# A change to a kernel

A Trainium2 kernel in raw Bass. Each change is traced through the code before it is run; then its result is given, and at the end why.

## The inputs

From the reference program:

~~~python
D_MODEL = 1024
BATCH = 1
SEQ = 1024
DEPTH = 1
DEC_BATCH = 8
DEC_SEQ = 8
PAST_LEN = 8192
PAGE_SIZE = 128
N_BRANCH = 4
W_BR = D_MODEL // 2
POOL_WINDOWS = (2, 4, 8, 16)
N_POOL_GROUPS = 4
POOL_GW = W_BR // N_POOL_GROUPS
POOL_PREV = max(POOL_WINDOWS) - 1
SCONV_K = 3
CCONV_K = 31
CHUNK = 128
N_SGU_GROUPS = 4
SGU_GW = W_BR // N_SGU_GROUPS
N_MEM = 256
N_XHEADS = 4
XHEAD_DIM = D_MODEL // N_XHEADS
D_FF = 4 * D_MODEL
EPS = 1e-6
SPLIT_POINTS = (W_BR, 2 * W_BR, 3 * W_BR, 4 * W_BR, 6 * W_BR, 8 * W_BR)
PROJ_W = 8 * W_BR + N_BRANCH * D_MODEL
kernel_name = 'gated_parallel_pool_conv_sgu_conformer_decoder_step'
~~~

The reference program's inputs, by name, type and shape:

~~~text
x_prompt: float32 [1, 1024, 1024]
x_sample: float32 [8, 8, 1024]
state_pool: float32 [1, 8, 15, 512]
state_sconv: float32 [1, 8, 2, 512]
state_cconv: float32 [1, 8, 30, 512]
cache_mem_k: float32 [1, 8, 256, 4, 256]
cache_mem_v: float32 [1, 8, 256, 4, 256]
mem_prompt: float32 [1, 256, 1024]
norm_mix_g: float32 [1, 1024]
w_in: float32 [1, 1024, 8192]
pool_w: float32 [1, 4, 128, 128]
pool_scale: float32 [1, 512]
sconv_w: float32 [1, 3, 512]
sgu_ln_g: float32 [1, 512]
sgu_ln_b: float32 [1, 512]
sgu_w: float32 [1, 4, 128, 128]
sgu_b: float32 [1, 4, 128]
cconv_w: float32 [1, 31, 512]
cconv_b: float32 [1, 512]
cconv_ln_g: float32 [1, 512]
cconv_ln_b: float32 [1, 512]
w_branch: float32 [1, 4, 512, 1024]
b_gate: float32 [1, 4, 1024]
w_mix_out: float32 [1, 1024, 1024]
norm_x_g: float32 [1, 1024]
norm_mem_g: float32 [1, 1024]
w_xq: float32 [1, 1024, 1024]
w_xk: float32 [1, 1024, 1024]
w_xv: float32 [1, 1024, 1024]
w_xo: float32 [1, 1024, 1024]
norm_ffn_g: float32 [1, 1024]
w_ff1: float32 [1, 1024, 4096]
w_ff2: float32 [1, 4096, 1024]
norm_f_g: float32 [1024]
~~~

## The kernel

This version passes the check below. Parts that the changes do not touch are left out, as marked.

~~~python
from contextlib import ExitStack
import concourse.bass as bass
from concourse import mybir
F32 = mybir.dt.float32
F32R = mybir.dt.float32r
ALU = mybir.AluOpType
ACT = mybir.ActivationFunctionType
AX_X = mybir.AxisListType.X
P = 128
D_MODEL = 1024
SEQ = 1024
DEC_B, DEC_L = 8, 8
N_SAMPLE = DEC_B * DEC_L
T = SEQ + N_SAMPLE
W_BR = 512
KT = D_MODEL // P
CT = W_BR // P
# ... lines 18 to 23 left out
POOL_H, SCONV_H, CCONV_H = 15, 2, 30
SCONV_K, CCONV_K = 3, 31
TOK_TILES = [(i * P, min(P, T - i * P)) for i in range(9)]
CW = 364
CHUNKS = [(0, CW), (CW, CW), (2 * CW, T - 2 * CW)]
TAIL = SEQ - 2 * CW
VA_CCW, VA_SCW, VA_PSC, VA_CCB, VA_LNG, VA_LNB, VA_SLG, VA_SLB, VA_N = 0, 31, 34, 35, 36, 37, 38, 39, 40
VB_MIX, VB_X, VB_FFN, VB_MEM, VB_GATE, VB_N = 0, 2, 4, 6, 8, 16
TILE = T * 4
REGION = KT * TILE
EXT_D = CCONV_H + SEQ + DEC_B * (CCONV_H + DEC_L)
EXT_A = POOL_H + SEQ + DEC_B * (POOL_H + DEC_L)
EXT_B = SCONV_H + SEQ + DEC_B * (SCONV_H + DEC_L)
IN_A, IN_BH, IN_BB, IN_BC, IN_CU, IN_CV, IN_DA, IN_DB, IN_G = 0, 4, 8, 12, 16, 20, 24, 28, 32
BRANCHES = [2, 0, 1, 3]
PHASE1 = ([("D", 0), ("D", 1)] + [("CV", g) for g in range(4)] +
          [("D", 2), ("K", 0), ("K", 1), ("D", 3), ("K", 2), ("D", 4), ("K", 3), ("D", 5), ("K", 4),
           ("D", 6), ("K", 5), ("D", 7), ("K", 6), ("K", 7)])
# ... lines 42 to 52 left out
N_OF = {step: N_P0 + 9 + n for n, step in enumerate(step for step in PHASE1 if step[0] != "K")}
N_CU = N_P0 + 9 + len(N_OF)
# ... lines 55 to 82 left out
assert sum(TAPS_D.values()) + sum(sum(t) for t in TAPS_CU) + sum(TAPS_A + TAPS_B) == CT * CCONV_K
# ... lines 84 to 94 left out
def _build(nc, a, o, scratch, ctx):
    base = nc.sbuf_base + (-nc.sbuf_base) % 32
    def at(name, shape, offset, dt=F32):
        return nc.alloc_sbuf_tensor_at(name, shape, dt, offset=base + offset)
    def S(name):
        return ctx.enter_context(nc.semaphore(name))
# ... lines 101 to 104 left out
    o_c = o_t + 3 * TILE
# ... lines 106 to 108 left out
    tmp = [at(f"tmp{i}", [P, T], o_t + i * TILE) for i in range(3)]
    ident = at("ident", [P, P], o_c)
    vec_b = at("vec_b", [P, VB_N * 4], o_c + 512)
    ones = at("ones", [P, 1], o_c + 768)
    assert o_c + 800 <= nc.sbuf_usable_end - base
    h_hi = at("h_hi", [P, KT, T], Q[0], F32R)
    h_lo = at("h_lo", [P, KT, T], Q[1], F32R)
    x_res = at("x_res", [P, KT, T], Q[0])
    xs_hi = at("xs_hi", [P, KT, T], Q[1], F32R)
    xs_lo = at("xs_lo", [P, KT, T], Q[2], F32R)
    merged = at("merged", [P, KT, T], Q[4])
    br_hi = [at(f"br_hi{i}", [P, CT, T], Q[3 - i], F32R) for i in range(2)]
    br_lo = [at(f"br_lo{i}", [P, CT, T], Q[3 - i] + CT * TILE, F32R) for i in range(2)]
    mv_hi = at("mv_hi", [P, KT, T], Q[3], F32R)
    mv_lo = at("mv_lo", [P, KT, T], Q[4], F32R)
    slots_d = at("slots_d", [P, 5, EXT_D], R1)
    xn = at("xn", [P, 2, 1024], R1)
    fbuf = at("fbuf", [P, 2, 1024], R1 + 8192)
    ws_raw = at("ws_raw", [P, HEADS, P], R1 + 16384)
    bd_raw = at("bd_raw", [N_SAMPLE, HEADS, N_SAMPLE], R1 + 18432)
    cc_raw = at("cc_raw", [120, 2, W_BR], R1 + 19456)
    pl_raw = at("pl_raw", [120, W_BR], R1 + 23552)
    oA = R1 + 27200
    xring = at("xring", [P, 4, 1024], oA)
    ext_a = at("ext_a", [P, 2, EXT_A], oA)
    sums = at("sums", [P, 2, EXT_A], oA + 9792)
    pooled = at("pooled", [P, T], oA + 19584)
    mem_hi = at("mem_hi", [P, KT, N_MEM], oA + 16384, F32R)
    mem_lo = at("mem_lo", [P, KT, N_MEM], oA + 24576, F32R)
    kv_out = at("kv_out", [P, MT, W_BR], oA + 12288)
    tail_d = at("tail_d", [N_SAMPLE, 2, W_BR], oA + 8192)
    tail_a = at("tail_a", [N_SAMPLE, 2, W_BR], oA + 23936)
    tail_b = at("tail_b", [N_SAMPLE, 2, W_BR], oA)
    v_out = at("v_out", [N_SAMPLE, W_BR], oA)
    oV = R1 + 59968
    v_tok = at("v_tok", [P, 9, W_BR], oV)
    b_h = at("b_h", [P, T], Q[4])
    ext_b = at("ext_b", [P, EXT_B], Q[4] + TILE)
# ... lines 147 to 152 stand in the diff
    st_pool = at("st_pool", [P, CT, 120], oK + 3072)
    st_sc = at("st_sc", [P, CT, 16], oK + 4992)
    vec_a = at("vec_a", [P, VA_N * 4], oK + 5248)
    pool_wt = at("pool_wt", [P, CT, P], oK + 5888)
    small = at("small", [P, 128], oK + 7936)
    assert oK + 8448 <= 5 * REGION
    sc_raw = at("sc_raw", [16, W_BR], o_t)
    vec_raw = at("vec_raw", [VA_N + VB_N, W_BR], o_t + 2048)
    ln_g = at("ln_g", [P, W_BR], o_t)
    ln_b = at("ln_b", [P, W_BR], o_t + 2048)
    bias_s = at("bias_s", [P, HEADS, P], o_t + TILE)
    tailbuf = at("tailbuf", [P, CT, CCONV_H + N_SAMPLE], o_t + TILE + 2048)
    ss = small[:, 0:11]
    bn = small[:, 16:70].rearrange("p (t s) -> p t s", t=9)
    bn_mv = small[:, 72:90].rearrange("p (t s) -> p t s", t=9)
    v_rstd = small[:, 91:100]
    inv_cnt = small[:, 104:119]
    kvring = at("kvring", [P, 4, MT * D_MODEL], Q[1])
    kt_hi = at("kt_hi", [P, KT, N_MEM], Q[1] + 32768, F32R)
    kt_lo = at("kt_lo", [P, KT, N_MEM], Q[1] + 40960, F32R)
    kt_s = at("kt_s", [P, 2, KT, N_MEM], Q[1] + 32768)
    v_hi = at("v_hi", [P, MT, D_MODEL], Q[1] + 49152, F32R)
    v_lo = at("v_lo", [P, MT, D_MODEL], Q[1] + 57344, F32R)
    ptm = at("ptm", [P, DEC_B, 2 * HEADS * N_SAMPLE], Q[1] + 49152)
    p_s = at("p_s", [N_SAMPLE, D_MODEL], Q[1] + 65536)
    pt_hi = [at(f"pt_hi{i}", [P, MT, 512], (o_t + TILE, Q[1])[i], F32R) for i in range(2)]
    pt_lo = [at(f"pt_lo{i}", [P, MT, 512], (o_t + 2 * TILE, Q[1] + 4096)[i], F32R) for i in range(2)]
    qm = [at(f"qm{i}", [P, KT * N_SAMPLE], o_t + TILE + (i // 2) * TILE + (i % 2) * 2048) for i in range(4)]
    probs = at("probs", [P, 4, N_MEM], o_t)
    sm = at("sm", [P, 60], o_t + 4096)
    y_tok = at("y_tok", [P, 9, D_MODEL], Q[1])
    gf = at("gf", [P, D_MODEL], Q[1] + 36864)
    junk = at("junk", [P, 2, D_MODEL], Q[1] + 40960)
    fst = at("fst", [P, 3, 9], Q[1] + 49152)
    PS = ctx.enter_context(nc.psum_tensor("PS", [P, 8, 512], F32))
    def pset(n):
        k = (n + (N_XO if n >= N_XO else 0)) % 2
        return PS[:, 3 * k:3 * k + 3, :]
    def accumulated(n, sems):
        return sems[n % 2], n // 2 + 1
    def y_bank(G):
        return PS[:, 6 + G, :] if G < 2 else pset(N_FF + 62)[:, 0, :]
    def flat(ap):
        return ap.rearrange("p a b -> p (a b)")
    def spans(ap):
        return [ap[:, 0:2 * CW].rearrange("p (c n) -> p c n", c=2), ap[:, 2 * CW:T]]
    def pspans(n):
        s = pset(n)
        return [s[:, 0:2, 0:CW], s[:, 2, 0:T - 2 * CW]]
    def pieces(ap):
        return [ap[:, 0:2 * CW].rearrange("p (c n) -> p c n", c=2), ap[:, 2 * CW:SEQ],
                ap[:, SEQ:T].rearrange("p (b l) -> p b l", b=DEC_B)]
    def ppieces(n):
        s = pset(n)
        return [s[:, 0:2, 0:CW], s[:, 2, 0:TAIL],
                s[:, 2, TAIL:TAIL + N_SAMPLE].rearrange("p (b l) -> p b l", b=DEC_B)]
    def epieces(ext, head):
        return [ext[:, head:head + 2 * CW].rearrange("p (c n) -> p c n", c=2), ext[:, head + 2 * CW:head + SEQ],
                eseq(ext, head, head)]
# ... lines 212 to 220 stand in the diff
    drained = [S("acc0_drained"), S("acc1_drained")]
# ... lines 222 to 227 stand in the diff
    def split_done(z, half=1):
        if Z_LANES <= z < S_GATE:
            return lane_split, z - Z_LANES + 1
        return w_split, 2 * pooled_slabs(z) + half + 1
    act_step, dve_step, pool_step = S("act_step"), S("dve_step"), S("pool_step")
    ident_ready, ones_ready, zeros_ready = S("ident_ready"), S("ones_ready"), S("zeros_ready")
    x_in = [S(f"x_in{i}") for i in range(4)]
    setup_in, maps_in, vec_in, bd_in, ws_masked = (S("setup_in"), S("maps_in"), S("vec_in"), S("bd_in"),
                                                    S("ws_masked"))
    sq_done, var_done, std_done, xn_ready = S("sq_done"), S("var_done"), S("std_done"), S("xn_ready")
    hhi_done, hlo_done = S("hhi_done"), S("hlo_done")
    late_in = S("late_in")
    outs = [S("ring_out0"), S("ring_out1")]
    ring_full = S("ring_full")
    state_out = S("state_out")
    v_var, v_std, v_norm = S("v_var"), S("v_std"), S("v_norm")
    v_rows_ready = S("v_rows_ready")
    sgu_out, conv_done = S("sgu_out"), S("conv_done")
    tails_ready, pool_in_ready = S("tails_ready"), S("pool_in_ready")
    kv_stored = S("kv_stored")
    dn_sum, dn_mean, dn_sq, dn_acc, dn_var, dn_std, dn_y, dn_out = (
        S("dn_sum"), S("dn_mean"), S("dn_sq"), S("dn_acc"), S("dn_var"), S("dn_std"), S("dn_y"), S("dn_out"))
    stage_in, br_hi_done, br_lo_done = S("stage_in"), S("br_hi_done"), S("br_lo_done")
    gated, mv_hi_done, mv_lo_done = S("gated"), S("mv_hi_done"), S("mv_lo_done")
    xres_in = [S(f"xres_in{i}") for i in range(4)]
    scaled, xs_hi_done, xs_lo_done, res_sq, sumsq = (
        S("scaled"), S("xs_hi_done"), S("xs_lo_done"), S("res_sq"), S("sumsq"))
    r_var, r_std, r_ready = S("r_var"), S("r_std"), S("r_ready")
    xs_used = S("xs_used")
    kv_in = [S(f"kv_in{i}") for i in range(4)]
    at_t, at_kh, at_kl, at_vh, at_vl = S("at_t"), S("at_kh"), S("at_kl"), S("at_vh"), S("at_vl")
    ks_a, ks_d, hid_hi = S("ks_a"), S("ks_d"), S("hid_hi")
    sc_ready, mx_ready, e_ready, rs_ready, p_ready, pt_ready, pt_hi_done, pt_lo_done, pv_ready, o_hi, o_lo = (
        S("sc_ready"), S("mx_ready"), S("e_ready"), S("rs_ready"), S("p_ready"), S("pt_ready"), S("pt_hi_done"),
        S("pt_lo_done"), S("pv_ready"), S("o_hi"), S("o_lo"))
# ... lines 263 to 309 left out
    def _(sp):
        def slab(z, src, i=None, per=0, kts=KT):
# ... lines 312 to 316 left out
            dst = w_raw[:, z % 2, :].rearrange("p (k n) -> p k n", k=kts)
            sp.dma_start(dst, src).then_inc(w_in_dram[z % 2], 16)
# ... lines 319 to 328 left out
        def load(dst, src, sem=setup_in):
            sp.dma_start(dst, src, allow_slow_non_contiguous=True).then_inc(sem, 16)
# ... lines 331 to 348 left out
        load(bias_s[:, :, :], a["sgu_b"][0].unsqueeze(0).broadcast_to([P, HEADS, P]), maps_in)
# ... lines 350 to 356 left out
        for ct in range(CT):
# ... lines 358 to 361 left out
        for ct in range(CT):
            slab(S_A + ct, w_in[:, :, (IN_A + ct) * P:(IN_A + ct + 1) * P])
        for ct in range(CT):
# ... lines 365 to 397 left out
        def kv_load(n):
            if n < 2:
                src = kv_dram[n]
            else:
                name = "cache_mem_k" if n < 10 else "cache_mem_v"
                src = a[name][0, (n - 2) % 8].rearrange("m h d -> m (h d)")
            sp.dma_start(kvring[:, n % 4, :].rearrange("p (m d) -> p m d", m=MT),
                         src.rearrange("(m p) d -> p m d", p=P)).then_inc(kv_in[n % 4], 16)
# ... lines 406 to 431 left out
        sp.dma_start(gf[:, :], a["norm_f_g"].unsqueeze(0).broadcast_to([P, D_MODEL])).then_inc(gf_in, 16)
        square(S_FF + 56, w_ff2[3], 2, 8)
        for t, (t0, tw) in enumerate(TOK_TILES):
            sp.wait_ge(y_ready, t + 1)
            dst = o["y_prompt"][0][t0:t0 + tw, :] if t < 8 else o["y_sample"].rearrange("b l d -> (b l) d")
            sp.dma_start(dst, y_tok[0:tw, t, :]).then_inc(y_out[t % 4], 16)
# ... lines 438 to 440 left out
    def _(pool):
# ... lines 442 to 444 left out
        nc.gpsimd.affine_select(out=ident[:, :], in_=ident[:, :], compare_op=ALU.not_equal, fill=1.0, base=0,
                                pattern=[[-1, P]], channel_multiplier=1).then_inc(ident_ready, 1)
        chain.link(nc.gpsimd.memset(bd_raw[:, :, :], 0.0))
        pool.wait_ge(pool_step, 2)
        for b in range(DEC_B):
            pool.dma_start(bd_raw[8 * b:8 * b + 8, :, 8 * b:8 * b + 8],
                           a["sgu_w"][0, :, 0:8, 0:8].rearrange("g t s -> t g s"),
                           allow_slow_non_contiguous=True).then_inc(bd_in, 16)
        def split(z, i=None):
            pool.wait_ge(w_in_dram[z % 2], 16 * (z // 2 + 1) if i is None else i * 16 + 16 * (z // 2 + 1))
            if i is not None:
                pool.wait_ge(w_begun, i * 2 + z)
            for half in range(2):
                cols = slice(512 * half, 512 * half + 512)
                nc.gpsimd.tensor_tensor(w_hi[:, z % 2, cols], w_raw[:, z % 2, cols],
                                        ones[:, 0:1].broadcast_to([P, 512]), ALU.mult).then_inc(w_hi_done, 1)
                count = 2 * pooled_slabs(z) + half + 1
                pool.wait_ge(w_hi_done, count if i is None else i * 4 + count)
                nc.gpsimd.tensor_tensor(w_lo[:, z % 2, cols], w_raw[:, z % 2, cols],
                                        w_hi[:, z % 2, cols].bitcast(F32), ALU.subtract).then_inc(w_split, 1)
        split(0)
        pool.wait_ge(bd_in, 16 * DEC_B)
        pool.wait_ge(setup_in, SETUP)
        nc.gpsimd.affine_select(out=ws_raw[:, :, :], in_=ws_raw[:, :, :], compare_op=ALU.is_ge, fill=0.0, base=0,
                                pattern=[[0, HEADS], [-1, P]], channel_multiplier=1).then_inc(ws_masked, 1)
        nc.gpsimd.affine_select(out=bd_raw[:, :, :], in_=bd_raw[:, :, :], compare_op=ALU.is_ge, fill=0.0, base=0,
                                pattern=[[0, HEADS], [-1, N_SAMPLE]], channel_multiplier=1).then_inc(ws_masked, 1)
        for t in range(11):
            pool.wait_ge(hhi_done, t + 1)
            pool.wait_ge(*scaled_tile(t))
            hi, lo = hsplit(t)
            fb = fbuf[:, t % 2, 0:KT * x_height(t)].rearrange("p (k n) -> p k n", k=KT)
            nc.gpsimd.tensor_tensor(lo, fb, hi.bitcast(F32), ALU.subtract).then_inc(hlo_done, 1)
            if t == 8:
                split(1)
# ... lines 480 to 485 stand in the diff
        pool.wait_ge(kv_in[1], 16)
        pool.wait_ge(ready[(N_Q + 7) % 2], (N_Q + 7) // 2 + 1)
        nc.gpsimd.tensor_tensor(flat(v_hi[:, :, :]), kvring[:, 1, :], ones[:, 0:1].broadcast_to([P, MT * D_MODEL]),
                                ALU.mult).then_inc(at_vh, 1)
        pool.wait_ge(at_vh, 1)
        nc.gpsimd.tensor_tensor(flat(v_lo[:, :, :]), kvring[:, 1, :], flat(v_hi[:, :, :]).bitcast(F32),
                                ALU.subtract).then_inc(at_vl, 1)
        pool.wait_ge(pv_ready, 14)
        for r in range(4):
            ins = nc.gpsimd.memset(qm[r][:, :], 0.0)
        ins.then_inc(qm_zero, 1)
        pool.wait_ge(pv_ready, 16)
        nc.gpsimd.memset(ptm[:, :, :], 0.0).then_inc(ptm_zero, 1)
        with pool.Fori(0, (S_END - S_XO) // 2) as i:
            for j in range(2):
                split(S_XO + j, i)
    @block.tensor
    def _(pe):
        tr = nc.tensor.transpose
        mmul = nc.tensor.matmul
        def take(n, i=None, per=0):
            if i is None:
                if n >= 2:
                    pe.wait_ge(drained[n % 2], n // 2)
            else:
                pe.wait_ge(drained[n % 2], i * (per // 2) + n // 2)
        def take_aux(name):
            if AUX[name] > 0:
                pe.wait_ge(aux_drained, AUX[name])
        def terms(slot, ofs, r_hi, r_lo):
            wh, wl = w_hi[:, slot, ofs:ofs + P], w_lo[:, slot, ofs:ofs + P]
            return ((wh, r_hi), (wh, r_lo), (wl, r_hi))
        def wait_half(z, half, i=None, per_z=0):
            sem, count = split_done(z, half)
            pe.wait_ge(sem, count if i is None else i * (2 * per_z) + count)
        def product(n, z, r_hi, r_lo, i=None, per_n=0, per_z=0, kts=KT, ofs=None, wait_slab=True, arrive=None,
                    between=None, signal=True, used=None):
            take(n, i, per_n)
            acc = pset(n)
            first = wait_slab
            for kt in range(kts):
# ... lines 527 to 531 left out
                for e, (w, r) in enumerate(terms(z % 2, o0, r_hi, r_lo)):
                    for c, (c0, cw) in enumerate(CHUNKS):
                        mm = mmul(acc[:, c, 0:cw], w, r[:, kt, c0:c0 + cw],
                                  start=(kt == 0 and e == 0), stop=(kt == kts - 1 and e == 2))
                        if first:
                            mm.then_inc(w_begun, 1)
                            first = False
# ... lines 539 to 545 left out
        def ones_sum(n, tile, wait):
            take(n)
            pe.wait_ge(*wait)
            for c, (c0, cw) in enumerate(CHUNKS):
                mm = mmul(pset(n)[:, c, 0:cw], ones[:, 0:1].broadcast_to([P, P]), tile[:, c0:c0 + cw],
# ... lines 551 to 567 left out
        def square_sum(name, n, count):
            take_aux(name)
            pe.wait_ge(sumsq, count)
            for c in range(3):
                dst = PS[:, 6 + c, :] if c < 2 else pset(n)[:, 2, CW:CW + N_SAMPLE]
                mm = mmul(dst, ones[:, 0:1].broadcast_to([P, P]), tmp[0][:, 512 * c:min(512 * c + 512, T)],
# ... lines 574 to 603 left out
        def v_prompt(g):
            take_aux(f"v{g}a")
            n = N_OF["CV", g]
# ... lines 607 to 610 left out
        def v_sample(g):
            take_aux(f"v{g}b")
            tr(PS[0:N_SAMPLE, 6, 0:P], vring[:, g % 2, SEQ:T], ident[:, :]).then_inc(aux_ready, 1)
        def tails(name, head, count):
            take_aux(name)
            pe.wait_ge(tails_ready, count)
            for ct in range(CT):
                tr(PS[0:N_SAMPLE, 6, ct * P:(ct + 1) * P], tailbuf[:, ct, CCONV_H:], ident[:, :])
                mm = tr(PS[0:head, 7, ct * P:(ct + 1) * P], tailbuf[:, ct, 0:head], ident[:, :])
# ... lines 620 to 651 left out
        n_first = N_OF["D", 0]
# ... lines 653 to 689 left out
        between = {("D", 1): {0: [lambda: normalised(9)], 2: [lambda: normalised(10)], 4: [conv_states],
# ... lines 691 to 693 left out
                   ("D", 2): v_rows(3, 8)}
        pe.wait_ge(aux_drained, AUX["m0"])
        for z, (kind, j) in enumerate(PHASE1):
            if kind == "K":
                kv_group(f"K{j // 4}", z, j % 4)
            elif z > 0:
                product(N_OF[kind, j], z, h_hi, h_lo, between=between.get((kind, j)))
        for g in range(HEADS):
            product(N_CU + 2 * g, S_CU + 3 * g, h_hi, h_lo)
            if g == 0:
                tails("tail_d", CCONV_H, CT)
# ... lines 705 to 708 left out
            acc = flat(pset(n))
            for t in range(8):
                mmul(acc[:, t * P:(t + 1) * P], v_tok[:, t, g * P:(g + 1) * P], ws_t[:, g, :], start=True, stop=True)
            mmul(acc[:, SEQ:T], v_tok[0:N_SAMPLE, 8, g * P:(g + 1) * P], bd_t[:, g, :],
# ... lines 713 to 726 left out
        for ct in range(CT):
# ... lines 728 to 827 left out
        for b in range(DEC_B):
# ... lines 829 to 843 left out
        sample_scores(DEC_B - 1)
# ... lines 845 to 850 left out
        for b in range(DEC_B):
# ... lines 852 to 893 left out
        def y_sample_rows(m):
            take_aux(f"y{m}b")
            tr(PS[0:N_SAMPLE, 6, 0:P], x_res[:, m, SEQ:T], ident[:, :]).then_inc(aux_ready, 1)
# ... lines 897 to 919 left out
    def _(act):
# ... lines 921 to 930 left out
        def load(dst, src, sem):
            act.dma_start(dst, src, allow_slow_non_contiguous=True).then_inc(sem, 16)
# ... lines 933 to 938 left out
        def ring_free(k):
            if k >= 2:
                act.wait_ge(outs[k % 2], 16 * (k // 2))
        vectors = [(vec_raw[row:row + a[name].shape[1], :], a[name][0])
                   for name, row in (("cconv_w", VA_CCW), ("sconv_w", VA_SCW))]
        vectors += [(vec_raw[row:row + 1, :], a[name]) for name, row in (
            ("pool_scale", VA_PSC), ("cconv_b", VA_CCB), ("cconv_ln_g", VA_LNG), ("cconv_ln_b", VA_LNB),
# ... lines 946 to 950 left out
        for dst, src in vectors[:4]:
            load(dst, src, vec_in)
# ... lines 953 to 968 left out
        for s_ in range(9 + 3):
# ... lines 970 to 973 left out
            if s_ < 2:
                for dst, src in (vectors[4:8], vectors[8:])[s_]:
                    load(dst, src, vec_in)
            if 3 <= s_ < 12:
                token_hi(s_ - 3)
            if s_ == 2:
# ... lines 980 to 982 left out
                copy(vec_a[:, :].rearrange("p (r c) -> p r c", c=CT), tables[:, 0:VA_N, :])
# ... lines 984 to 988 left out
            if s_ == 8:
# ... lines 990 to 992 left out
                for dst, name in ((ln_g, "sgu_ln_g"), (ln_b, "sgu_ln_b")):
                    load(dst[:, :], a[name].broadcast_to([P, W_BR]), late_in)
        load(o["new_pool_sample"][0][:, 0:POOL_H - DEC_L, :], a["state_pool"][0][:, DEC_L:, :], state_out)
        load(o["new_cconv_sample"][0][:, 0:CCONV_H - DEC_L, :], a["state_cconv"][0][:, DEC_L:, :], state_out)
        def memory_hi_and_states():
# ... lines 998 to 1001 left out
            for half in range(2):
                for ct in range(CT):
                    ins = copy(eheads(slots_d[:, ct + 1, :], CCONV_H)[:, 4 * half:4 * half + 4, :],
                               PS[:, 6 + half, ct * 120:(ct + 1) * 120].rearrange("p (b l) -> p b l", b=4))
            ins.then_inc(aux_drained, 1)
        def x_out(t):
# ... lines 1008 to 1012 left out
            act.dma_start(xt_dram[:, :, t0:t0 + tw].rearrange("k p t -> p k t"),
                          oring[:, t % 2, 0:KT * tw].rearrange("p (k t) -> p k t", k=KT)).then_inc(outs[t % 2], 16)
# ... lines 1015 to 1020 left out
        def store_ring(k, dst, ready_sem, count):
            act.wait_ge(ready_sem, count)
            act.dma_start(dst, oring[:, k % 2, :]).then_inc(outs[k % 2], 16)
        def store_rows(aux_name, stage, head, new, out_prompt, out_sample):
            act.wait_ge(aux_ready, AUX[aux_name] + 1)
            copy(stage[:, 0, :], PS[0:N_SAMPLE, 6, :])
            copy(stage[0:head, 1, :], PS[0:head, 7, :]).then_inc(aux_drained, 1)
            act.wait_ge(aux_drained, AUX[aux_name] + 1)
            act.dma_start(out_prompt[0, 0], stage[0:head, 1, :]).then_inc(state_out, 16)
            for b in range(DEC_B):
                act.dma_start(out_sample[0, b][out_sample.shape[2] - new:, :],
                              stage[DEC_L * (b + 1) - new:DEC_L * (b + 1), 0, :]).then_inc(state_out, 16)
        def kv_rows(which, g):
# ... lines 1034 to 1041 left out
            for dst in (out, kv_dram[which]):
                act.dma_start(dst[:, g * W_BR:(g + 1) * W_BR].rearrange("(m p) c -> p m c", p=P),
                              kv_out[:, :, :]).then_inc(kv_stored, 16)
        for z, (kind, j) in enumerate(PHASE1):
            if z not in (7, 12, 16):
                slab_hi(z + 1)
            if kind == "D" and j == 4:
                act.wait_ge(v_var, 1)
                nc.scalar.activation(v_rstd, v_rstd, ACT.Sqrt).then_inc(v_std, 1)
            if kind == "D" and j % 2 == 0:
                if j > 0:
                    n = N_OF["D", j - 1]
# ... lines 1054 to 1059 left out
                drain(N_OF["D", j], tmp[2][:, :], ACT.Sigmoid)
# ... lines 1061 to 1064 left out
            if kind == "CV":
# ... lines 1066 to 1072 left out
                drain(N_OF["CV", j], vring[:, j % 2, :], ACT.Gelu_apprx_tanh)
            if kind == "K" and j % 4 == 3:
                kv_rows(0, j // 4)
        for g in range(HEADS):
# ... lines 1077 to 1081 left out
            if g == 0:
                store_rows("tail_d", tail_d, CCONV_H, DEC_L, o["new_cconv_prompt"], o["new_cconv_sample"])
# ... lines 1084 to 1096 left out
        def extend(g):
# ... lines 1098 to 1100 left out
            if g == 2:
                act.wait_ge(tails_ready, CT + 1)
            wait_ready(n)
            e = ext_a[:, g % 2, :]
            copy(eheads(e, POOL_H), st_pool[:, g, :].rearrange("p (b l) -> p b l", b=DEC_B))
# ... lines 1106 to 1111 left out
        for g in range(CT):
# ... lines 1113 to 1118 left out
            drain(n, oring[:, (RING_A + g) % 2, :], scale=va(VA_PSC, g))
            store_ring(RING_A + g, br_dram[0, g], drained[n % 2], n // 2 + 1)
            slab_hi(S_A + 3 + g)
        def stage_load(u, i=None):
            q, ct = u // 4, u % 4
            k = BRANCHES[q]
            if i is None:
                if u >= 1:
                    act.wait_ge(br_lo_done, u)
                act.wait_ge(outs[(RING_OF[k] + ct) % 2], 16 * ((RING_OF[k] + ct) // 2 + 1))
                act.dma_start(stage_of(q), br_dram[k, ct]).then_inc(stage_in, 16)
            else:
                act.wait_ge(br_lo_done, i * 2 + u)
                src = br_dram[k][bass.ds(i * 2 + ct, 1)].rearrange("o p t -> p (o t)")
                act.dma_start(stage_of(q), src).then_inc(stage_in, 16)
# ... lines 1134 to 1141 left out
        for ct in range(CT):
            if ct == 0:
                store_rows("tail_a", tail_a, POOL_H, DEC_L, o["new_pool_prompt"], o["new_pool_sample"])
# ... lines 1145 to 1155 left out
            if ct == 1:
                act.wait_ge(dn_mean, 1)
                for c in range(CT):
                    if c >= 2:
                        act.wait_ge(dn_acc, c - 1)
                    nc.scalar.activation(tmp[2 if c == 0 else 0][:, :], slots_d[:, c, 0:T],
# ... lines 1162 to 1166 left out
        for ct in range(CT):
# ... lines 1168 to 1170 left out
            nc.scalar.activation(oring[:, k % 2, :], slots_d[:, ct, 0:T], ACT.Silu, bias=va(VA_LNB, ct),
                                 scale=va(VA_LNG, ct)).then_inc(dn_out, 1)
# ... lines 1173 to 1175 left out
        for j in range(2):
            act.wait_ge(outs[j], 16 * len(range(j, 25, 2)))
# ... lines 1178 to 1217 left out
        def query_hi(m, n, i=None):
            act.wait_ge(drained[n % 2], n // 2 + 1 if i is None else i + (n // 2 + 1))
            dst = mv_hi[:, m, :] if i is None else flat(mv_hi[:, bass.ds(i * 2 + m, 1), :])
            copy(dst, tmp[1 + m % 2][:, :]).then_inc(mv_hi_done, 1)
# ... lines 1222 to 1258 left out
        for b in range(DEC_B):
# ... lines 1260 to 1268 left out
        act.wait_ge(so_ready, DEC_B)
        copy(p_s[:, :].rearrange("p (h d) -> p h d", h=HEADS), PS[0:N_SAMPLE, 4:8, 0:HEAD_DIM]).then_inc(so_copied, 1)
        act.wait_ge(so_t, 1)
        copy(mv_hi[:, :, SEQ:T], PS[:, 3, :].rearrange("p (k t) -> p k t", k=KT)).then_inc(so_hi, 1)
        residual_tiles(1, N_XO)
        root(1)
        def hidden(m, n, count, i=None):
            act.wait_ge(drained[n % 2], n // 2 + 1 if i is None else i + (n // 2 + 1))
            act.wait_ge(hid_ready, count if i is None else i * 2 + count)
            nc.scalar.activation(tmp[2][:, :], tmp[1][:, :], ACT.Square).then_inc(relu_done, 1)
            act.wait_ge(relu_done, count + 1 if i is None else i * 2 + (count + 1))
            dst = mv_hi[:, m, :] if i is None else flat(mv_hi[:, bass.ds(i * 2 + m, 1), :])
            copy(dst, tmp[2][:, :]).then_inc(hid_hi, 1)
# ... lines 1282 to 1325 left out
    def _(dve):
# ... lines 1327 to 1338 left out
        def token_scaled(t):
# ... lines 1340 to 1342 left out
            if t >= 2:
                dve.wait_ge(hhi_done, t - 1)
                dve.wait_ge(hlo_done, t - 1)
            h = x_height(t)
            row = VB_MIX if t < 9 else VB_MEM
            gain = vec_b[:, 4 * row:4 * row + KT].unsqueeze(2).broadcast_to([P, KT, h])
            v.tensor_tensor(fbuf[:, t % 2, 0:KT * h].rearrange("p (k n) -> p k n", k=KT),
                            tile_psum(t)[:, 0:KT * h].rearrange("p (k n) -> p k n", k=KT),
                            gain, ALU.mult).then_inc(scaled_tile(t)[0], 1)
        def token_normalised(t):
            h = x_height(t)
            dve.wait_ge(std_done, t + 1)
            link(v.reciprocal(ss[0:h, t:t + 1], ss[0:h, t:t + 1]))
            if t >= 2:
                dve.wait_ge(*tile_transposed(t - 2))
            v.tensor_scalar(xn[0:h, t % 2, :], xring[0:h, t % 4, :], ss[0:h, t:t + 1], None,
                            ALU.mult).then_inc(xn_ready, 1)
        for s_ in range(11 + 2):
            if s_ < 11:
                h = x_height(s_)
                dve.wait_ge(sq_done, s_ + 1)
                v.tensor_scalar(ss[0:h, s_:s_ + 1], ss[0:h, s_:s_ + 1], 1.0 / D_MODEL, EPS, ALU.mult,
                                ALU.add).then_inc(var_done, 1)
            if 1 <= s_ <= 11:
                token_normalised(s_ - 1)
            if s_ >= 2:
                token_scaled(s_ - 2)
        dve.wait_ge(hlo_done, 11)
        dve.wait_ge(hhi_done, 11)
        dve.wait_ge(aux_ready, AUX["cc"] + 1)
        for ct in range(CT):
            ins = v.memset(slots_d[:, ct + 1, 0:CCONV_H], 0.0)
        link(ins)
        def conv_taps(count):
            for _ in range(count):
                ct, j = taps[0] // CCONV_K, taps[0] % CCONV_K
# ... lines 1379 to 1396 stand in the diff
            dve.wait_ge(lane_hi, z - Z_LANES + 1)
            v.tensor_tensor(w_lo[:, z % 2, :], w_raw[:, z % 2, :], w_hi[:, z % 2, :].bitcast(F32),
                            ALU.subtract).then_inc(lane_split, 1)
            conv_taps(TAPS_D.get(z, 0))
        def keep_tails(ext, head, ct):
            v.tensor_copy(tailbuf[:, ct, 0:head], ext[:, SEQ:SEQ + head])
            v.tensor_copy(tailbuf[:, ct, CCONV_H:].rearrange("p (b l) -> p b l", b=DEC_B),
                          eseq(ext, head, head)).then_inc(tails_ready, 1)
        def v_normalised(t0):
            for t in range(t0, t0 + 3):
                tw = TOK_TILES[t][1]
                vt = v_tok[0:tw, t, :]
                v.tensor_scalar(vt, vt, bn_mv[0:tw, t, 0:1], v_rstd[0:tw, t:t + 1], ALU.subtract,
                                ALU.mult).then_inc(v_norm, 1)
        def sample_v_rows():
            dve.wait_ge(v_norm, 9)
            dve.wait_ge(aux_ready, AUX["x8"] + 1)
            link(v.tensor_tensor(v_out[:, :], v_tok[0:N_SAMPLE, 8, :], ln_g[0:N_SAMPLE, :], ALU.mult))
            v.tensor_tensor(v_out[:, :], v_out[:, :], ln_b[0:N_SAMPLE, :], ALU.add).then_inc(v_rows_ready, 1)
        for ct in range(CT):
            n, n_b = N_OF["D", 2 * ct + 1], N_OF["D", 2 * ct]
            wait_ready(n)
            dve.wait_ge(drained[n_b % 2], n_b // 2 + 1)
            ext = slots_d[:, ct + 1, :]
            for s, g, d in zip(ppieces(n), pieces(tmp[2]), epieces(ext, CCONV_H)):
                ins = v.tensor_tensor(d, s, g, ALU.mult)
            ins.then_inc(drained[n % 2], 1)
            dve.wait_ge(drained[n % 2], n // 2 + 1)
            keep_tails(ext, CCONV_H, ct)
            if ct == 1:
                slab_lo(11)
                dve.wait_ge(aux_drained, AUX["v3b"] + 1)
                for t, (t0, tw) in enumerate(TOK_TILES):
                    ins = v.bn_stats(bn[0:tw, t, :], v_tok[0:tw, t, :])
                link(ins)
                for t, (t0, tw) in enumerate(TOK_TILES):
                    ins = v.bn_aggr(bn_mv[0:tw, t, :], bn[0:tw, t, :])
                link(ins)
                v.tensor_scalar(v_rstd.unsqueeze(2), bn_mv[:, :, 1:2], EPS, None, ALU.add).then_inc(v_var, 1)
                dve.wait_ge(v_std, 1)
                link(v.reciprocal(v_rstd, v_rstd))
# ... lines 1438 to 1443 stand in the diff
                v.tensor_tensor(flat(bias_s[:, :, :]), PS[:, 6, :], flat(bias_s[:, :, :]),
                                ALU.add).then_inc(aux_drained, 1)
                for z in range(4, 11):
# ... lines 1447 to 1462 stand in the diff
        for g in range(HEADS):
            n = N_CU + 2 * g + 1
            k = RING_C + g
            z = S_CU + 3 * g
            slab_lo(z + 2)
            conv_taps(TAPS_CU[g][0])
            slab_lo(z + 3)
            wait_ready(n)
            dve.wait_ge(drained[(n - 1) % 2], (n - 1) // 2 + 1)
            dve.wait_ge(outs[k % 2], 16 * (k // 2))
            acc, dst = flat(pset(n)), oring[:, k % 2, :]
            v.scalar_tensor_tensor(out=dst[:, 0:SEQ].rearrange("p (n t) -> p n t", n=8),
                                   in0=acc[:, 0:SEQ].rearrange("p (n t) -> p n t", n=8), scalar=va(VA_SLG, g),
                                   in1=bias_s[:, g, :].unsqueeze(1).broadcast_to([P, 8, P]),
                                   op0=ALU.mult, op1=ALU.add)
            v.scalar_tensor_tensor(out=dst[:, SEQ:T].rearrange("p (n t) -> p n t", n=DEC_B),
                                   in0=acc[:, SEQ:T].rearrange("p (n t) -> p n t", n=DEC_B), scalar=va(VA_SLG, g),
                                   in1=bias_s[:, g, 0:DEC_L].unsqueeze(1).broadcast_to([P, DEC_B, DEC_L]),
                                   op0=ALU.mult, op1=ALU.add).then_inc(drained[n % 2], 1)
            dve.wait_ge(drained[n % 2], n // 2 + 1)
            v.tensor_tensor(dst, dst, vring[:, g % 2, :], ALU.mult).then_inc(sgu_out, 1)
            slab_lo(z + 4)
            conv_taps(TAPS_CU[g][1])
        dve.wait_ge(aux_drained, AUX["V1"] + 1)
        dve.wait_ge(aux_drained, AUX["tail_d"] + 1)
        dve.wait_ge(kv_stored, 8 * 16)
        dve.wait_ge(state_out, 16 * (2 + 9 + 1))
        for j in range(2):
            ins = v.memset(ext_a[:, j, 0:POOL_H], 0.0)
        link(ins)
        for g in range(CT):
            n = N_A_IN[g]
            dve.wait_ge(drained[n % 2], n // 2 + 1)
            e = ext_a[:, g % 2, :]
            keep_tails(e, POOL_H, g)
            src = e
            for lv in range(g + 1):
                s = 1 << lv
                dst = sums[:, lv % 2, :]
                lo = 2 * s - 1
                link(v.tensor_tensor(dst[:, lo:EXT_A], src[:, lo:EXT_A], src[:, lo - s:EXT_A - s], ALU.add))
                src = dst
# ... lines 1505 to 1507 left out
            pairs = ((pooled[:, 0:SEQ], src[:, POOL_H:POOL_H + SEQ], e[:, POOL_H:POOL_H + SEQ]),
                     (pooled[:, SEQ:T].rearrange("p (b l) -> p b l", b=DEC_B), eseq(src, POOL_H, POOL_H),
                      eseq(e, POOL_H, POOL_H)))
            for dst, sm_, x_ in pairs:
                ins = v.scalar_tensor_tensor(out=dst, in0=sm_, scalar=1.0 / w, in1=x_, op0=ALU.mult,
                                             op1=ALU.subtract)
            link(ins)
            link(v.tensor_tensor(pooled[:, 0:w - 1], src[:, POOL_H:POOL_H + w - 1], inv_cnt[:, 0:w - 1], ALU.mult))
# ... lines 1516 to 1533 left out
        for ct in range(CT):
# ... lines 1535 to 1539 left out
            v.tensor_copy(eheads(ext_b, SCONV_H), st_sc[:, ct, :].rearrange("p (b l) -> p b l", b=DEC_B))
            for s, g, d in zip(ppieces(n_c), pieces(b_h), epieces(ext_b, SCONV_H)):
                ins = v.tensor_tensor(d, s, g, ALU.mult)
# ... lines 1543 to 1546 left out
            acc = vring[:, 0, :]
            for j in range(SCONV_K):
                w = va(VA_SCW + j, ct)
                for dst, src in ((acc[:, 0:SEQ], ext_b[:, j:j + SEQ]),
                                 (acc[:, SEQ:T].rearrange("p (b l) -> p b l", b=DEC_B), eseq(ext_b, SCONV_H, j))):
                    if j == 0:
                        ins = v.tensor_scalar(dst, src, w, None, ALU.mult)
                    else:
                        ins = v.scalar_tensor_tensor(out=dst, in0=src, scalar=w, in1=dst, op0=ALU.mult, op1=ALU.add)
                link(ins)
            if ct == 0:
                conv_taps(TAPS_B[1])
                for c in range(1, CT):
                    ins = v.tensor_tensor(tmp[2][:, :], slots_d[:, 0, 0:T] if c == 1 else tmp[2][:, :],
                                          slots_d[:, c, 0:T], ALU.add)
# ... lines 1562 to 1564 left out
            if ct == 1:
                n = N_MEAN
                wait_ready(n)
                for c in range(CT):
                    for s, d in zip(pspans(n), spans(slots_d[:, c, 0:T])):
                        ins = v.scalar_tensor_tensor(out=d, in0=s, scalar=-1.0 / W_BR, in1=d, op0=ALU.mult,
                                                     op1=ALU.add)
# ... lines 1572 to 1574 left out
            if ct == 2:
                n = N_VAR
                wait_ready(n)
                for s, d in zip(pspans(n), spans(tmp[2])):
                    ins = v.tensor_scalar(d, s, 1.0 / W_BR, EPS, ALU.mult, ALU.add)
# ... lines 1580 to 1583 left out
            dve.wait_ge(outs[k % 2], 16 * (k // 2))
            wait_ready(nb_)
            for s, x_, d in zip(pspans(nb_), spans(acc), spans(oring[:, k % 2, :])):
                ins = v.tensor_tensor(d, s, x_, ALU.mult)
# ... lines 1588 to 1593 left out
            if ct == 2:
                dve.wait_ge(dn_std, 1)
                link(v.reciprocal(tmp[2][:, :], tmp[2][:, :]))
                for c in range(CT):
                    v.tensor_tensor(slots_d[:, c, 0:T], slots_d[:, c, 0:T], tmp[2][:, :], ALU.mult).then_inc(dn_y, 1)
            if ct == 1:
                for c in range(1, CT):
                    dve.wait_ge(dn_sq, c + 1)
                    v.tensor_tensor(tmp[2][:, :], tmp[2][:, :], tmp[0][:, :], ALU.add).then_inc(dn_acc, 1)
# ... lines 1603 to 1605 left out
        assert taps[0] == CT * CCONV_K
        for j in range(2):
            dve.wait_ge(outs[j], 16 * len(range(j, 25, 2)))
        dve.sem_inc(gated, 1)
        for q in range(4):
            with dve.Fori(0, 2) as i:
                for mm_ in range(4):
# ... lines 1613 to 1618 left out
                    for s, d in zip(pspans(n), spans(g_t)):
                        ins = v.tensor_tensor(d, s, d, ALU.mult)
# ... lines 1621 to 1625 left out
                    else:
                        v.tensor_tensor(m_t, m_t, g_t[:, :], ALU.add).then_inc(gated, 1)
# ... lines 1628 to 1634 left out
        def residual_tiles(ph, n0, row):
# ... lines 1636 to 1638 left out
            with dve.Fori(0, 4) as i:
                for j in range(2):
# ... lines 1641 to 1644 left out
                    for s, d in zip(pspans(n), spans(x_f)):
                        ins = v.tensor_tensor(d, s, d, ALU.add)
                    ins.then_inc(drained[n % 2], 1)
                    dve.wait_ge(drained[n % 2], i + (n // 2 + 1))
                    v.tensor_scalar(tmp[1][:, :], x_f, vec_b[:, bass.ds(i * 2 + (4 * row + j), 1)], None,
                                    ALU.mult).then_inc(scaled, 1)
                    dve.wait_ge(res_sq, i * 2 + (8 * ph + j + 1))
                    v.tensor_tensor(tmp[0][:, :], tmp[0][:, :], tmp[2][:, :], ALU.add).then_inc(sumsq, 1)
# ... lines 1653 to 1658 left out
        def inverse_rms(ph, n):
            dve.wait_ge(aux_ready, AUX[f"sum{ph}"] + 1)
            v.tensor_scalar(tmp[0][:, 0:SEQ], flat(PS[:, 6:8, :]), 1.0 / D_MODEL, EPS, ALU.mult,
                            ALU.add).then_inc(aux_drained, 1)
            wait_ready(n)
            dve.wait_ge(aux_drained, AUX[f"sum{ph}"] + 1)
            v.tensor_scalar(tmp[0][:, SEQ:T], pset(n)[:, 2, CW:CW + N_SAMPLE], 1.0 / D_MODEL, EPS, ALU.mult,
                            ALU.add).then_inc(r_var, 1)
# ... lines 1667 to 1673 left out
        def query(m, n, count, i=None):
# ... lines 1675 to 1677 left out
            for s, r, d in zip(pspans(n), spans(tmp[0]), spans(t_)):
                ins = v.tensor_tensor(d, s, r, ALU.mult)
            ins.then_inc(drained[n % 2], 1)
            dve.wait_ge(drained[n % 2], cnt)
            dve.wait_ge(mv_hi_done, count + 1 if i is None else i * 2 + (count + 1))
# ... lines 1683 to 1695 left out
        def row_max(u):
            k = u % 4
            dve.wait_ge(sc_ready, u + 1)
            link(v.tensor_reduce(sm[:, k:k + 1], PS[:, k, 0:N_MEM], AX_X, ALU.max))
            v.tensor_scalar(sm[:, 4 + k:5 + k], sm[:, k:k + 1], -scale, None, ALU.mult).then_inc(mx_ready, 1)
        def masked_query(b):
            q3 = qm[b % 4][:, :].rearrange("p (k t) -> p k t", k=KT)
            if b >= 4:
                dve.wait_ge(ss_ready, b - 3)
                link(v.memset(q3[:, :, DEC_L * (b - 4):DEC_L * (b - 3)], 0.0))
            s0 = SEQ + DEC_L * b
            v.tensor_tensor(q3[:, :, DEC_L * b:DEC_L * (b + 1)], mv_hi[:, :, s0:s0 + DEC_L].bitcast(F32),
                            mv_lo[:, :, s0:s0 + DEC_L].bitcast(F32), ALU.add).then_inc(qm_ready, 1)
# ... lines 1709 to 1733 left out
        for b in range(DEC_B):
# ... lines 1735 to 1740 left out
        dve.wait_ge(ss_ready, DEC_B)
        n64 = N_SAMPLE
        link(v.tensor_reduce(sm[0:n64, 16:20], PS[0:n64, 4:8, 0:N_MEM], AX_X, ALU.max))
        v.tensor_scalar(sm[0:n64, 20:24], sm[0:n64, 16:20], -scale, None, ALU.mult).then_inc(sm_mx, 1)
        dve.wait_ge(sm_e, HEADS)
        link(v.reciprocal(sm[0:n64, 28:32], sm[0:n64, 24:28]))
        for h in range(HEADS):
            ps_h = p_s[:, h * N_MEM:(h + 1) * N_MEM]
            ins = v.tensor_scalar(ps_h, ps_h, sm[0:n64, 28 + h:29 + h], None, ALU.mult)
# ... lines 1750 to 1753 left out
        for b in range(DEC_B):
            ins = v.tensor_copy(ptm[:, b, :].rearrange("p (j t) -> p j t", t=n64)[:, :, DEC_L * b:DEC_L * (b + 1)],
                                blocks[:, :, DEC_L * b:DEC_L * (b + 1)])
        ins.then_inc(sm_pt, 1)
        dve.wait_ge(so_hi, 1)
        v.tensor_tensor(mv_lo[:, :, SEQ:T], PS[:, 3, :].rearrange("p (k t) -> p k t", k=KT),
                        mv_hi[:, :, SEQ:T].bitcast(F32), ALU.subtract).then_inc(so_lo, 1)
        residual_tiles(1, N_XO, VB_FFN)
        inverse_rms(1, N_FF)
        def hidden(m, n, count, i=None):
            cnt = n // 2 + 1 if i is None else i + (n // 2 + 1)
            dve.wait_ge(ready[n % 2], cnt)
            for s, r, d in zip(pspans(n), spans(tmp[0]), spans(tmp[1])):
                ins = v.scalar_tensor_tensor(out=d, in0=s, scalar=0.0, in1=r, op0=ALU.max, op1=ALU.mult)
            ins.then_inc(drained[n % 2], 1)
            dve.wait_ge(hid_hi, count + 1 if i is None else i * 2 + (count + 1))
# ... lines 1770 to 1772 left out
        for c in range(4):
# ... lines 1774 to 1785 left out
            with dve.Fori(0, 4 if c < 3 else 3) as i:
                for j in range(2):
# ... lines 1788 to 1790 left out
                    for s, d in zip(pspans(n), spans(x_f)):
                        ins = v.tensor_tensor(d, s, d, ALU.add)
# ... lines 1793 to 1795 left out
        for s, d in zip(pspans(n), spans(x_res[:, KT - 2, :])):
            ins = v.tensor_tensor(d, s, d, ALU.add)
        ins.then_inc(drained[n % 2], 1)
        def add_last(c):
# ... lines 1800 to 1802 left out
            v.tensor_tensor(x_, pset(N_FF + 63)[:, c, 0:cw], x_, ALU.add).then_inc(last_added, 1)
        def y_root(G):
# ... lines 1805 to 1807 left out
            link(v.tensor_tensor(f[0], f[0], f[1], ALU.add))
            link(v.tensor_tensor(f[0], f[0], f[2], ALU.add))
            v.tensor_scalar(f[0], f[0], 1.0 / D_MODEL, EPS, ALU.mult, ALU.add).then_inc(fs_var, 1)
            dve.wait_ge(fs_std, G + 1)
            link(v.reciprocal(f[0], f[0]))
        def y_scaled(G):
            for t in Y_GROUPS[G]:
                tw = TOK_TILES[t][1]
                y_ = y_tok[0:tw, t, :]
                v.scalar_tensor_tensor(out=y_, in0=y_, scalar=fst[0:tw, 0, t:t + 1], in1=gf[0:tw, :],
                                       op0=ALU.mult, op1=ALU.mult).then_inc(y_ready, 1)
# ... lines 1819 to 1831 left out
_OUTS = {
    "y_prompt": (1, SEQ, D_MODEL),
    "y_sample": (DEC_B, DEC_L, D_MODEL),
    "new_pool_prompt": (1, 1, POOL_H, W_BR),
    "new_sconv_prompt": (1, 1, SCONV_H, W_BR),
    "new_cconv_prompt": (1, 1, CCONV_H, W_BR),
    "mem_k_prompt": (1, 1, N_MEM, HEADS, HEAD_DIM),
    "mem_v_prompt": (1, 1, N_MEM, HEADS, HEAD_DIM),
    "new_pool_sample": (1, DEC_B, POOL_H, W_BR),
    "new_sconv_sample": (1, DEC_B, SCONV_H, W_BR),
    "new_cconv_sample": (1, DEC_B, CCONV_H, W_BR),
    "sgu_v_sample": (1, DEC_B, DEC_L, W_BR),
# ... lines 1844 to 1864 left out
~~~

## The check

Each version is built for the chip and then run in the instruction-level simulator with its race detector on. The run must end, and the outputs must be finite and agree with the reference within bounds. A version can fail by a data race, a semaphore race, a deadlock, NaN or inf, wrong values, a read of memory that it has not written, or a refusal by the build. The simulator fills memory that was never written with NaN and refuses most reads of bytes that still belong to an earlier tile.

## Change 1, to the kernel above

~~~diff
--- before.py
+++ after.py
@@ -147,6 +147,7 @@
     oR = R1 + 78464
     vring = at("vring", [P, 2, T], oR)
     oring = at("oring", [P, 2, T], oR + 2 * TILE)
+    prod = at("prod", [P, DEC_B, DEC_L, CCONV_K], oR + 2 * TILE)
     oK = oR + 4 * TILE
     ws_t = at("ws_t", [P, HEADS, P], oK)
     bd_t = at("bd_t", [N_SAMPLE, HEADS, N_SAMPLE], oK + 2048)
@@ -212,9 +213,14 @@
     def eseq(ext, head, first):
         s = ext[:, head + SEQ:head + SEQ + DEC_B * (head + DEC_L)].rearrange("p (b l) -> p b l", b=DEC_B)
         return s[:, :, first:first + DEC_L]
+    def eseqs(ext, head, first, count):
+        s = ext[:, head + SEQ:head + SEQ + DEC_B * (head + DEC_L)].rearrange("p (b l) -> p b l", b=DEC_B)
+        return s[:, :, first:first + count]
     def eheads(ext, head):
         s = ext[:, head + SEQ:head + SEQ + DEC_B * (head + DEC_L)].rearrange("p (b l) -> p b l", b=DEC_B)
         return s[:, :, 0:head]
+    def sample_sums(ct):
+        return slots_d[:, ct + 1, CCONV_H + SEQ:CCONV_H + SEQ + N_SAMPLE]
     def va(row, ct):
         return vec_a[:, 4 * row + ct:4 * row + ct + 1]
     ready = [S("acc0_ready"), S("acc1_ready")]
@@ -222,6 +228,7 @@
     aux_ready, aux_drained = S("aux_ready"), S("aux_drained")
     w_in_dram = [S("w_raw0"), S("w_raw1")]
     w_hi_done, w_split, w_begun = S("w_hi_done"), S("w_split"), S("w_begun")
+    sample_prod, sample_sum = S("sample_prod"), S("sample_sum")
     lane_hi, lane_split = S("lane_hi"), S("lane_split")
     def pooled_slabs(z):
         return z if z < Z_LANES else z - (S_GATE - Z_LANES)
@@ -480,6 +487,17 @@
         for z in range(2, Z_LANES):
             pool.wait_ge(w_begun, z)
             split(z)
+        for ct in range(CT):
+            n = N_OF["D", 2 * ct + 1]
+            pool.wait_ge(drained[n % 2], n // 2 + 1)
+            if ct >= 1:
+                pool.wait_ge(sample_sum, ct)
+            taps_w = vec_a[:, 4 * VA_CCW:4 * (VA_CCW + CCONV_K)].rearrange("p (j c) -> p c j", c=4)[:, ct, :]
+            for l in range(DEC_L):
+                ins = nc.gpsimd.tensor_tensor(prod[:, :, l, :],
+                                              eseqs(slots_d[:, ct + 1, :], CCONV_H, l, CCONV_K),
+                                              taps_w.unsqueeze(1).broadcast_to([P, DEC_B, CCONV_K]), ALU.mult)
+            ins.then_inc(sample_prod, 1)
         with pool.Fori(0, (S_XO - S_GATE) // 2) as i:
             for j in range(2):
                 split(S_GATE + j, i)
@@ -1379,18 +1397,23 @@
                 taps[0] += 1
                 acc, ext = slots_d[:, ct, 0:T], slots_d[:, ct + 1, :]
                 w = va(VA_CCW + j, ct)
-                pairs = ((acc[:, 0:SEQ], ext[:, j:j + SEQ]),
-                         (acc[:, SEQ:T].rearrange("p (b l) -> p b l", b=DEC_B), eseq(ext, CCONV_H, j)))
-                for dst, src in pairs:
-                    if j == 0:
-                        ins = v.tensor_scalar(dst, src, w, va(VA_CCB, ct), ALU.mult, ALU.add)
-                    else:
-                        ins = v.scalar_tensor_tensor(out=dst, in0=src, scalar=w, in1=dst, op0=ALU.mult, op1=ALU.add)
+                dst, src = acc[:, 0:SEQ], ext[:, j:j + SEQ]
+                if j == 0:
+                    v.tensor_scalar(acc[:, SEQ:T], sample_sums(ct), va(VA_CCB, ct), None, ALU.add)
+                    ins = v.tensor_scalar(dst, src, w, va(VA_CCB, ct), ALU.mult, ALU.add)
+                else:
+                    ins = v.scalar_tensor_tensor(out=dst, in0=src, scalar=w, in1=dst, op0=ALU.mult, op1=ALU.add)
                 if j == CCONV_K - 1:
                     ins.then_inc(conv_done, 1)
                     dve.wait_ge(conv_done, ct + 1)
                 else:
                     link(ins)
+        def sample_reduced(ct):
+            dve.wait_ge(sample_prod, ct + 1)
+            dve.wait_ge(tails_ready, ct + 1)
+            v.tensor_reduce(sample_sums(ct).rearrange("p (b l) -> p b l", b=DEC_B), prod[:, :, :, :], AX_X,
+                            ALU.add).then_inc(sample_sum, 1)
+            dve.wait_ge(sample_sum, ct + 1)
         def slab_lo(z):
             if not Z_LANES <= z < S_GATE:
                 return
@@ -1438,6 +1461,7 @@
                 dve.wait_ge(late_in, 32)
                 slab_lo(12)
             if ct == 0:
+                sample_reduced(0)
                 slab_lo(3)
                 dve.wait_ge(maps_in, 32)
                 dve.wait_ge(aux_ready, AUX["rs"] + 1)
@@ -1447,16 +1471,19 @@
                     slab_lo(z)
             if ct == 1:
                 v_normalised(0)
+                sample_reduced(1)
                 slab_lo(13)
                 slab_lo(14)
             if ct == 2:
                 slab_lo(15)
                 v_normalised(3)
+                sample_reduced(2)
                 for z in range(16, 19):
                     slab_lo(z)
             if ct == 3:
                 slab_lo(19)
                 slab_lo(20)
+                sample_reduced(3)
                 v_normalised(6)
                 sample_v_rows()
                 slab_lo(21)
~~~

### Trace

1. The diff, in order.
- `prod`: `[P, 8, 8, 31]` fp32 at `oR + 2 * TILE`, the address of `oring`.
- `eseqs`, `sample_sums`: views of `slots_d`. The second is columns 1054 to 1117 of slot ct+1.
- Semaphores `sample_prod`, `sample_sum`.
- Pool: after the slab splits, four rounds of eight products from `slots_d` and `vec_a` into `prod`.
- DVE `conv_taps`: the sample part leaves the taps. At j == 0 it is taken from `sample_sums(ct)` plus bias.
- DVE `sample_reduced(ct)`: reduces `prod` into `sample_sums(ct)`. Called once per ct.

2. Sizes. T = 1024 + 64 = 1088, so TILE = 4352. `prod` takes 8·8·31·4 = 7936 bytes and `oring` takes 8704. `prod` stays inside `oring`, and `oK` begins at `oR + 4 * TILE`. Nothing beyond `oring` is touched. `prod` covers all of `oring[:, 0]` and 3584 bytes of `oring[:, 1]`.

3. Operand legality. `prod[:, :, l, :]` is [P, 8, 31] with steps 248 and 1. `eseqs(..., l, 31)` is [P, 8, 31], and its last index is 7 + 30 = 37 within rows of 38. The weight operand takes `vec_a` as (j c), giving 31 values at step 4 from ct, broadcast over b; this matches `va(VA_CCW + j, ct)` at 4·(0 + j) + ct. All operands are in SBUF, so Pool may read and write them. The reduce goes over the last axis of [P, 8, 8, 31] to [P, 8, 8], fp32. EXT_D = 30 + 1024 + 304 = 1358, so `sample_sums` ending at 1118 is in bounds.

4. Arithmetic. Output (b, l) is the sum over j of ext[b, l+j]·w_j. The old tap used `eseq(ext, 30, j)`, which is index j + l. They agree. The bias is added once at j == 0 and `va(VA_CCB, ct)` is a legal pointer scalar. Only the summation order changes.

5. Does the reduce destroy something still needed? It writes slot ct+1 from 1054, which holds the sample ext rows. Pool has finished reading them by `dve.wait_ge(sample_prod, ct + 1)`. Pool marks only the eighth product, and its cores each keep their own partitions in program order, so every core finished the earlier seven. The tail copy reads the same rows and is covered by `tails_ready, ct + 1`. Prompt taps read up to column 30 + 1024 - 1 = 1053. The reduce starts at 1054, so the two do not meet.

6. Does acc of the next channel tile overwrite sums early? acc for ct+1 is slot ct+1, columns 0 to 1087, overlapping `sample_sums(ct)`. That write comes at j == 0 of ct+1, after all taps of ct, and the sums were consumed at j == 0 of ct. `link` and `conv_done` order them on DVE.

7. Are the sums there before j == 0? For ct 0, `sample_reduced(0)` precedes `slab_lo(3)`. For ct 1, `slab_lo(11)` and `slab_lo(12)` come before `sample_reduced(1)`. Whether `TAPS_D` lets tap 31 fall that early stands in left-out lines, so this is undecided.

8. Reuse of `prod` between rounds. Round ct ≥ 1 waits `sample_sum, ct`, which the reduce of ct-1 increments on completion. Ordered. The eight products of one round write disjoint l.

9. Does a wait cycle arise? DVE waits for `sample_prod` 1, Pool waits for `drained` of D1, which DVE increments before `sample_reduced(0)`. Pool's earlier `split(z)` waits on `w_begun` by PE, for slabs before Z_LANES only. Later rounds wait for D3, D5, D7, each drained before the matching reduce. Pool's gate splits now begin after D7, and in PHASE1 the slabs from Z_LANES come from ACT and DVE. No cycle appears.

10. Ext heads. Pool reads columns 0 to 29 of each sample row, which ACT writes with `copy(eheads(slots_d[:, ct + 1, :], CCONV_H)...)`, raising `aux_drained`. Pool waits for `drained` of D1 only. `conv_states` sits at position 4 inside D1 on PE, so the copy may come late. DVE's taps come after a `lane_hi` wait on ACT, but Pool has none. A later `take_aux` inside D1 could give the order; lines 691 to 693 are left out. This is a second, open hazard.

11. Who else uses `oring` while `prod` lives? ACT's `x_out(t)` stores to `xt_dram` from `oring[:, t % 2, 0:KT * tw]` and increments `outs[t % 2]`. The final waits use `range(j, 25, 2)`: 25 stores, of which four branches times four tiles give 16, leaving the nine `x_out` stores. `ring_free(k)` waits only for store k-2.

12. When do they run? Branch C is the first branch to write the ring, after PHASE1, with k = `RING_C + g`. So the nine `x_out` stores lie before it. `sample_v_rows` waits `aux_ready, AUX["x8"] + 1` before it writes `v_out` over `xring` slot 0, at ct == 3. At ct == 1 DVE already waited for `aux_drained, AUX["v3b"] + 1`. The separate later wait points to x8 coming after v3b, hence to transposes and `x_out` copies inside PHASE1, where Pool also fills `prod`. The exact call places are left out.

13. Is Pool ordered against them under either placing? Pool's new waits are `drained[n % 2]`, `sample_sum`; none is on `outs` or `ring_full`. If the copies are in PHASE1, ACT writes `oring` while Pool writes and DVE reads `prod`, and nothing in ACT's printed waits names `sample_sum`. If they all came earlier, stores 7 and 8 still read `oring` by DMA, and the ordering a kernel author has for a DMA is its completion semaphore, as the Trainium skill's DMA page says. The printed waits for those are `dve.wait_ge(outs[k % 2], 16 * (k // 2))` in the CU loop, after all of `prod`'s use. So `prod` and `oring` share bytes with no ordering visible.

14. Weighing. The unordered sharing of `oring` is met first and does not depend on tap counts. The ext heads and the tap position of ct 1 are possible extras. Overwritten products would also give wrong values, but the race detector should speak sooner. The forecast is a data race between Pool's writes of `prod` and the `x_out` copies or stores.

Verdict before the run: it fails with a data race (chance of passing: 20 in 100).

### Result

The version read memory that it had not written, or went out of bounds.

~~~text
RuntimeError: Attempt to read data for sbuf tensor oring_92 (id: 49) accessed memory that's potentially conflicting with
  - prod_93 (line 98, 
~~~

## Trying a fix

Step 13 found it: the message's `oring_92` (id 49) and `prod_93` are `oring` and `prod`, sharing bytes without order; the text is cut after "line 98". The repair needs bytes no ring store uses: columns 1088 to 1335 of slot 0 hold one l. Steps 7 and 10 are closed too.

~~~diff
--- before.py
+++ after.py
@@ -148,5 +148,4 @@
     vring = at("vring", [P, 2, T], oR)
     oring = at("oring", [P, 2, T], oR + 2 * TILE)
-    prod = at("prod", [P, DEC_B, DEC_L, CCONV_K], oR + 2 * TILE)
     oK = oR + 4 * TILE
     ws_t = at("ws_t", [P, HEADS, P], oK)
@@ -221,5 +220,7 @@
         return s[:, :, 0:head]
     def sample_sums(ct):
-        return slots_d[:, ct + 1, CCONV_H + SEQ:CCONV_H + SEQ + N_SAMPLE]
+        first = T if ct else SEQ
+        return slots_d[:, ct, first:first + N_SAMPLE]
+    prod = slots_d[:, 0, T:T + DEC_B * CCONV_K].rearrange("p (b j) -> p b j", b=DEC_B)
     def va(row, ct):
         return vec_a[:, 4 * row + ct:4 * row + ct + 1]
@@ -491,12 +492,13 @@
             n = N_OF["D", 2 * ct + 1]
             pool.wait_ge(drained[n % 2], n // 2 + 1)
-            if ct >= 1:
-                pool.wait_ge(sample_sum, ct)
+            if ct == 0:
+                pool.wait_ge(aux_drained, AUX["cc"] + 1)
             taps_w = vec_a[:, 4 * VA_CCW:4 * (VA_CCW + CCONV_K)].rearrange("p (j c) -> p c j", c=4)[:, ct, :]
             for l in range(DEC_L):
-                ins = nc.gpsimd.tensor_tensor(prod[:, :, l, :],
-                                              eseqs(slots_d[:, ct + 1, :], CCONV_H, l, CCONV_K),
-                                              taps_w.unsqueeze(1).broadcast_to([P, DEC_B, CCONV_K]), ALU.mult)
-            ins.then_inc(sample_prod, 1)
+                if ct + l > 0:
+                    pool.wait_ge(sample_sum, DEC_L * ct + l)
+                nc.gpsimd.tensor_tensor(prod, eseqs(slots_d[:, ct + 1, :], CCONV_H, l, CCONV_K),
+                                        taps_w.unsqueeze(1).broadcast_to([P, DEC_B, CCONV_K]),
+                                        ALU.mult).then_inc(sample_prod, 1)
         with pool.Fori(0, (S_XO - S_GATE) // 2) as i:
             for j in range(2):
@@ -1410,9 +1412,10 @@
                     link(ins)
         def sample_reduced(ct):
-            dve.wait_ge(sample_prod, ct + 1)
             dve.wait_ge(tails_ready, ct + 1)
-            v.tensor_reduce(sample_sums(ct).rearrange("p (b l) -> p b l", b=DEC_B), prod[:, :, :, :], AX_X,
-                            ALU.add).then_inc(sample_sum, 1)
-            dve.wait_ge(sample_sum, ct + 1)
+            sums_ct = sample_sums(ct).rearrange("p (b l) -> p b l", b=DEC_B)
+            for l in range(DEC_L):
+                dve.wait_ge(sample_prod, DEC_L * ct + l + 1)
+                v.tensor_reduce(sums_ct[:, :, l], prod, AX_X, ALU.add).then_inc(sample_sum, 1)
+            dve.wait_ge(sample_sum, DEC_L * (ct + 1))
         def slab_lo(z):
             if not Z_LANES <= z < S_GATE:
@@ -1447,4 +1450,5 @@
             dve.wait_ge(drained[n % 2], n // 2 + 1)
             keep_tails(ext, CCONV_H, ct)
+            sample_reduced(ct)
             if ct == 1:
                 slab_lo(11)
@@ -1462,5 +1466,4 @@
                 slab_lo(12)
             if ct == 0:
-                sample_reduced(0)
                 slab_lo(3)
                 dve.wait_ge(maps_in, 32)
@@ -1472,5 +1475,4 @@
             if ct == 1:
                 v_normalised(0)
-                sample_reduced(1)
                 slab_lo(13)
                 slab_lo(14)
@@ -1478,5 +1480,4 @@
                 slab_lo(15)
                 v_normalised(3)
-                sample_reduced(2)
                 for z in range(16, 19):
                     slab_lo(z)
@@ -1484,5 +1485,4 @@
                 slab_lo(19)
                 slab_lo(20)
-                sample_reduced(3)
                 v_normalised(6)
                 sample_v_rows()
~~~

Each product needs 248 of the 270 columns after 1088 in slot 0, and alternating counts on `sample_prod` and `sample_sum` order its reuse. Sums of ct go to slot ct, whose sample rows are dead by then, so later l still find their inputs. The risks are that "cc" is not the heads' transpose, a left-out use of those columns, or a wait cycle from 32 handoffs; none shows in the printed lines. Chance of passing: 73 in 100.

The patched version passed the check.

The run confirms that moving `prod` into slot 0 cures the refusal; on a chip the patched version was not run. Neither the `AUX["cc"]` wait, which assumes from left-out lines that this group is the heads' transpose, nor the earlier `sample_reduced` calls were tested alone. For ct 0 the sums go to columns 1024 to 1087, where slot 0 has no sample rows. Given up: eight products per handoff, with Pool and DVE now alternating for each l.

## Why change 1 failed

The deciding rule is the check's: most reads are refused when their bytes belong to another tensor. The message supplies it; the Trainium skill's DMA page adds that only the full semaphore count shows a DMA finished. Before the change the printed `outs` waits kept the ring's own stores apart. A chip could be harmed: if the reader is an `x_out` store, products could be stored in `xt_dram` as activations.

The trace in hindsight. Steps 11 to 13 reached the cause. Step 14 went wrong in naming the form: "the race detector should speak sooner". It weighed the race detector only against wrong values and left the refusal of a read out. Here the bytes bear two names, `oring = at(...)` and `prod = at(...)` at one offset. When the second name has been written before an old-name read arrives, the refusal of that read can be what is met. The printed aliasing and the DMA read of `oring` were enough to see it.

Step 12 leaned on a later DVE wait to place x8 after v3b, which is only suggestive; the result supports a ring read after Pool's first writes, and the message does not name the reader.

Step 10's second hazard, Pool reading sample heads with no wait on ACT's copy, is not shown by the failing run. The patched version makes Pool wait for `AUX["cc"] + 1`; that this count covers the copy is likely, but the lines that tie them are left out. Step 7's question, whether tap 31 can come before `sample_reduced(1)`, is not settled by either run. The patched version makes it moot by reducing right after `keep_tails`, before the slab steps of that ct.

To carry over. When a new buffer is laid over a ring that DMAs read, order its writes, directly or through another engine, after the full count of the earlier ring stores on each slot that it covers, and order the ring's next write there after the new buffer's last use, or give the buffer bytes that nothing else uses in that span. If the old name can still be read after the new one is written, an ownership refusal may be met in place of a race report.
